# A change to a kernel

A Trainium2 kernel in raw Bass. Each change is traced through the code before it is run; then its result is given, and at the end why.

## The inputs

From the reference program:

~~~python
D_MODEL = 1024
BATCH = 1
SEQ = 512
DEPTH = 1
HEAD_DIM = 64
ATTN_HEADS = 8
ATTN_W = ATTN_HEADS * HEAD_DIM
CONV_W = 256
MEM_HEADS = 4
MEM_W = MEM_HEADS * HEAD_DIM
MIX_W = ATTN_W + CONV_W + MEM_W
N_MEM = 256
DILATED_PATTERNS = ((128, 1), (512, 4), (2048, 16))
ROPE_THETA = 500000.0
ROT_DIM = HEAD_DIM // 4
CONV_K = 31
FFN_CONV_K = 3
D_FF = 2816
IN_COLS = 3 * ATTN_W + 2 * CONV_W + MEM_W
SPLITS = (ATTN_W, 2 * ATTN_W, 3 * ATTN_W, 3 * ATTN_W + 2 * CONV_W)
NORM_EPS = 1e-6
NEG_INF = -1e30
DEPTH_2 = 2
FOX_HEADS = 8
NSA_HEADS = 8
NSA_KV_HEADS = 2
NSA_GROUP = NSA_HEADS // NSA_KV_HEADS
CMP_BLOCK = 32
CMP_STRIDE = 16
CMP_HIDDEN = 4 * HEAD_DIM
SEL_BLOCK = 64
SEL_TOPK = 16
WINDOW = 512
Q_BLOCK = 128
ROPE_DIM = HEAD_DIM // 4
D_FF_2 = 4 * D_MODEL
RMS_EPS = 1e-6
FORGET_BIAS_INIT = 3.0
FORCE_SCORE = 1e6
NEG_BIG = -1e30
FOX_W = FOX_HEADS * HEAD_DIM
NSA_W = NSA_HEADS * HEAD_DIM
KV_W = NSA_KV_HEADS * HEAD_DIM
D_IN = sum(SPLITS_2)
def setup_inputs(seed=0):
    out = dict(first_inputs(seed))
    for name, value in second_inputs(seed + 1).items():
        if name != "x":
            out[name + "_2"] = value
    return out
def setup_inputs(seed=0):
    import zlib
    import numpy as np
    out = dict(_drawn_inputs(seed))
    spreads = {}
    factors = {'mix_norm_g': 6.98,
     'mem_norm_g': 8.0,
     'q_norm_g': 8.0,
     'k_norm_g': 8.0,
     'mq_norm_g': 8.0,
     'mk_norm_g': 8.0,
     'conv_dw_b': 4.167,
     'conv_ln_g': 6.126,
     'conv_ln_b': 7.287,
     'ffn_norm_g': 3.717,
     'ffn_dw_b': 3.722,
     'norm_mix_2': 7.44,
     'b_forget_2': 5.378,
     'cmp_pos_2': 8.0,
     'cmp_b1_2': 8.0,
     'cmp_b2_2': 8.0,
     'norm_mlp_2': 3.831,
     'norm_final_2': 2.867}
    for name, (base, spread) in spreads.items():
        noise = np.random.default_rng([zlib.crc32(name.encode()), seed]).standard_normal(out[name].shape)
        drawn = base * np.exp(spread * noise) if base else spread * noise
        out[name] = __import__('jax').numpy.asarray(drawn.astype(out[name].dtype))
    for name, factor in factors.items():
        out[name] = (out[name] * factor).astype(out[name].dtype)
    return out
~~~

## The kernel

This version passes the check below. Parts that the changes do not touch are left out, as marked.

~~~python
import numpy as np
import concourse.bass as bass
from concourse import mybir
from contextlib import ExitStack
P = 128
S = 512
D = 1024
DC = D // P
HD = 64
NMEM = 256
CONV_K, CONV_W = 31, 256
HALO = CONV_K // 2
FF1, FF2 = 2816, 4096
LAYERS = 2
CMP_LEN, CMP_STEP = 32, 16
NCMP = (S - CMP_LEN) // CMP_STEP + 1
EPS = 1e-6
BIG = 1e30
TT = S // P
RING = 3
# ... lines 21 to 38 left out
def build(nc, xT, memT, positions, wstream, params, fconst, bconst, lncount, trig2, out):
# ... lines 40 to 43 left out
    with ctx:
        KIB = 1024
        base = 16512
        def at(name, shape, dtype, offset):
            return nc.alloc_sbuf_tensor_at(name, [P, *shape], dtype, offset=base + offset)
        def sem(name):
            return ctx.enter_context(nc.semaphore(name))
# ... lines 51 to 56 left out
        R = 84 * KIB
        T = R + 88 * KIB
# ... lines 59 to 86 left out
        qa = at("qa", [4, S], f32, R)
        ka = at("ka", [4, 2, S], f32, R + 8 * KIB)
        va = at("va", [TT, 512], f32, R + 24 * KIB)
        qb = at("qb", [4, S], f32, R + 32 * KIB)
        ksw = at("ksw", [2, 2, S], f32, R + 40 * KIB)
        vsw = at("vsw", [2, TT, P], f32, R + 48 * KIB)
        kc = at("kc", [2, NCMP], f32, R + 52 * KIB)
        vbd = at("vbd", [2, 256], f32, R + 52 * KIB + 512)
        hidc = at("hidc", [2, 2, 62], f32, R + 54 * KIB + 512)
        gates = at("gates", [TT, 24], f32, R + 55 * KIB + 512)
        c3 = at("c3", [S], bf16, R + 56 * KIB)
        lf = at("lf", [TT, 8], f32, R + 57 * KIB)
        fgs = at("fgs", [S], f32, R + 57 * KIB + 128)
        z32 = at("z32", [3, TT, 32], f32, R + 59 * KIB + 256)
# ... lines 101 to 105 left out
        cs2 = at("cs2", [2, S], f32, R + 82 * KIB)
        sg = at("sg", [2 * DC, S], f32, R)
# ... lines 108 to 119 left out
        tmp = at("tmp", [3, S], f32, T + 8 * KIB)
        t1 = at("t1", [S], f32, T + 14 * KIB)
# ... lines 122 to 130 left out
        Q = T + 16 * KIB
        par = at("par", [NPAR], f32, Q)
        Q += (NPAR * 4 + 31) // 32 * 32
        fc = at("fc", [5 * P + S + 32], f32, Q)
        Q += (5 * P + S + 32) * 4
        bc = at("bc", [2 * P + 4 * 248 + 8 * P], bf16, Q)
        Q += (2 * P + 4 * 248 + 8 * P) * 2
        neg_g = at("neg_g", [2], f32, Q)
        zero = at("zero", [1], f32, Q + 32 + 1024 + 512)
# ... lines 140 to 146 stand in the diff
        identb, causal = bc[:, 0:P], bc[:, P:2 * P]
        cmask = bc[:, 2 * P:2 * P + 4 * 248].rearrange("p (t n) -> p t n", t=4)
        headsel = bc[:, 2 * P + 4 * 248:].rearrange("p (h n) -> p h n", h=8)
        def pcol(name, i=0, n=1):
            a = PAR[name][0] + i
            return par[:, a:a + n]
        ps = [ctx.enter_context(nc.psum_tensor(f"bank{i}", [P, S], f32)) for i in range(8)]
        w_loaded = [sem(f"w_loaded{i}") for i in range(RING)]
        zero_set, w_rounded, w_split, blocks_done = sem("zero_set"), sem("w_rounded"), sem("w_split"), sem("blocks_done")
        x_loaded = [sem(f"x_loaded{n}") for n in range(4)]
        mem_loaded, par_loaded, mask_loaded, pos_loaded, lnc_loaded = (
            sem(n) for n in ("mem_loaded", "par_loaded", "mask_loaded", "pos_loaded", "lnc_loaded"))
# ... lines 159 to 165 stand in the diff
        rotated, roped, v_turned, v_kept = sem("rotated"), sem("roped"), sem("v_turned"), sem("v_kept")
        trig_angle, trig_ready = sem("trig_angle"), sem("trig_ready")
        scored, row_min, row_exp, p_turned, p_kept, pv_done, o_kept = (
            sem(n) for n in ("scored", "row_min", "row_exp", "p_turned", "p_kept", "pv_done", "o_kept"))
        conv_taps, ln_sum, ln_centred, ln_sq, ln_rt, ln_full, ln_hi, ln_lo = (
            sem(n) for n in ("conv_taps", "ln_sum", "ln_centred", "ln_sq", "ln_rt", "ln_full", "ln_hi", "ln_lo"))
        o_turned, o_hi, o_lo = sem("o_turned"), sem("o_hi"), sem("o_lo")
        ff_lin, ff_silu, ff_full, ff_sq, ff_hi, ff_lo = (
            sem(n) for n in ("ff_lin", "ff_silu", "ff_full", "ff_sq", "ff_hi", "ff_lo"))
        mix_full, mix_rounded, mix_split = sem("mix_full"), sem("mix_rounded"), sem("mix_split")
        fg_turned, fg_abs, fg_exp, fg_log, fg_cum, fg_parts = (
            sem(n) for n in ("fg_turned", "fg_abs", "fg_exp", "fg_log", "fg_cum", "fg_parts"))
        cmp_full, cmp_out, cmp_biased, cmp_rot, cmp_kept = (
            sem(n) for n in ("cmp_full", "cmp_out", "cmp_biased", "cmp_rot", "cmp_kept"))
        c_scored, c_shift, c_exp, c_prob, c_turned, c_kept, c_pv, c_o = (
            sem(n) for n in ("c_scored", "c_shift", "c_exp", "c_prob", "c_turned", "c_kept", "c_pv", "c_o"))
# ... lines 182 to 189 stand in the diff
            taken[who] += 1
            tiles.append((kind, i, block, n, len(tiles) % 4 if bank is None else bank, who, taken[who]))
            return len(tiles) - 1
        IN1 = []
        for kind, i in (("ga", 0), ("gg", 0), ("ga", 1), ("gg", 1), *(("q", c) for c in range(4)),
                        *(("k", c) for c in range(4)), ("qm", 0), ("qm", 1), ("km", 0), ("km", 1),
                        *(("v", c) for c in range(4)), ("vm", 0), ("vm", 1)):
            IN1.append(tile(kind, i, B_IN1 + len(IN1), 1))
# ... lines 198 to 204 stand in the diff
        for l in range(LAYERS):
            o = B_L + l * LAYER_BLOCKS
            ph = {"in": [tile(k, i, o + IN2 + n, 1) for n, (k, i) in enumerate(HEAD2)]}
            for n, four in enumerate(TURN2):
                c = o + TURNS + 6 * n
                ph["in"].append(tile("w1", n, c, 2))
                ph["in"] += [tile(k, i, c + 2 + m, 1) for m, (k, i) in enumerate(four)]
            ph["cmp"] = [t for t in ph["in"] if tiles[t][0] == "w1"]
            ph["gates"] = [tile("sig", n, o + GATES + n, 1, 3) for n in range(16)]
            ph["mix"] = [[tile(k, m, o + BOTH + m, 1, 2 * (m % 3) + n) for n, k in enumerate(("fox", "nsa"))]
                         for m in range(DC)]
            ph["out"] = [tile("add", m, o + OUT2 + m, 1) for m in range(DC)]
            for half in range(2):
                u = o + UPDOWN + 32 * half
# ... lines 219 to 231 stand in the diff
        U1 = [("b1", h, t) for h in range(8) for t in range(TT)] + [("mem", h, t) for h in range(4) for t in range(TT)]
        UF = [("fox", h, t) for h in range(8) for t in range(TT)]
        UN = [(k, h, t) for k in ("sel", "win") for h in range(8) for t in range(TT)]
        units, FIRST = list(U1), {"b1": 0}
        for l in range(LAYERS):
# ... lines 237 to 241 left out
        def width(u):
            kind, _, t = units[u][:3]
# ... lines 244 to 252 left out
        def _(sp):
# ... lines 254 to 258 left out
            def load(slot, b, unsplit_before=False):
                if unsplit_before:
                    sp.wait_ge(blocks_done, b + (1 - RING))
                else:
                    sp.wait_ge(w_split, b + (1 - RING))
                sp.dma_start(w_raw[:, slot, :], wstream[b]).then_inc(w_loaded[slot], 16)
# ... lines 265 to 275 left out
        def _(pool):
# ... lines 277 to 290 left out
            for b0, b1 in RUNS:
# ... lines 292 to 296 left out
                if b1 < NBLOCKS:
                    with pool.Fori(0, 4) as turn:
                        for j in range(6):
                            slot, loads = (b1 + j) % RING, turn * 2 + ((b1 + j) // RING + 1)
# ... lines 301 to 308 left out
        def _(pe):
            last_on_bank = {}
            def linear(t, hi, lo, cols_, chunks, ready=None, first_chunk=0, last=True, base=0, part=None):
                kind, i, block_, n, bank, _, _ = tiles[t]
# ... lines 313 to 317 left out
                for c in range(c0, c1):
# ... lines 319 to 327 left out
                    mm = nc.tensor.matmul(ps[bank][:, 0:cols_], wl, a_h, start=False, stop=c == chunks - 1)
                    if last and (j == 7 or c == chunks - 1):
                        mm.then_inc(blocks_done, 1)
            def linear_w1(t):
                kind, n, block_, _, bank, _, _ = tiles[t]
                pe.wait_ge(*took(last_on_bank[bank]))
                last_on_bank[bank] = t
                for c in range(16):
# ... lines 336 to 338 left out
                    mm = nc.tensor.matmul(ps[bank][:, 0:2 * NCMP], w_raw[:, b_ % RING, j * P:(j + 1) * P],
# ... lines 340 to 342 left out
            def norm_mean(n, cols_=S):
                last = (DC - 1) % 2
                for part in range(2):
# ... lines 346 to 353 left out
                    src = sq[:, last, :] if part else acc[:, :]
                    for t in range(cols_ // P):
                        mm = nc.tensor.matmul(ps[7][:, t:t + 1], src[:, t * P:(t + 1) * P], mean1024[:, 0:1],
                                              start=part == t == 0, stop=part == 1 and t == cols_ // P - 1)
                mm.then_inc(norm_sum, 1)
            def norm_spread(n, cols_=S):
                pe.wait_ge(norm_ri, n + 1)
                for t in range(cols_ // P):
                    col = ri[:, t:t + 1]
                    mm = nc.tensor.matmul(ps[7][:, t * P:(t + 1) * P], bass.AP(col.tensor, col.offset, [col.ap[0], [0, P]]),
# ... lines 364 to 376 left out
            def turn_tile(src, bank, n, rows=P):
                for t in range(n):
                    mm = nc.tensor.transpose(ps[bank][:, t * rows:(t + 1) * rows], src[0:rows, t * P:(t + 1) * P],
                                             ident[0:rows, 0:rows])
                return mm
# ... lines 382 to 385 left out
            def turn_out(src, bank):
                for t in range(TT):
                    mm = nc.tensor.transpose(ps[bank][:, t * P:(t + 1) * P], src[:, t, :], ident)
                mm.then_inc(o_turned, 1)
            def attend(u0, u1, gates_from=None, gate_tiles=()):
                for i in range(u0, u1 + 4):
                    if i < u1:
                        kind, h, t = units[i][:3]
                        bank, w = ps[i % 3], width(i)
# ... lines 395 to 404 left out
                        mm = nc.tensor.matmul(bank[:, 0:w], q_, k_, start=True, stop=plain)
                        if kind == "fox":
                            nc.tensor.matmul(bank[:, 0:w], headsel[0:96, h, :], c3[0:96, 0:w], start=False, stop=False)
                        if not plain:
                            mm = nc.tensor.matmul(bank[:, t * P:w], identb, causal, start=False, stop=True)
                        mm.then_inc(scored, 1)
                    j = i - 2
                    if u0 <= j < u1:
                        pe.wait_ge(row_exp, j + 1)
                        for c in range(width(j) // P):
                            mm = nc.tensor.transpose(ps[4 + j % 2 * 1][:, c * P:(c + 1) * P],
# ... lines 416 to 418 left out
                    if j >= u0:
# ... lines 420 to 425 left out
                        for c in range(n):
# ... lines 427 to 434 left out
                            mm = nc.tensor.matmul(ps[6 + j % 2][:, 0:HD], pT[:, j % 3, c * P:(c + 1) * P], v_,
# ... lines 436 to 446 left out
                    if gates_from is not None and i >= u1:
                        c = i - u1
                        if c == 3:
                            pe.wait_ge(*took(gate_tiles[-1]))
                        turn_out(oa[:, :, c * P:(c + 1) * P], turn_bank(u1, c))
            def between1(i):
                if i == LN_AT:
                    pe.wait_ge(conv_taps, 2 * CONV_K)
                    for c in range(2):
                        mm = nc.tensor.matmul(ps[3][:, :], mean256, conv_acc[:, c, :], start=c == 0, stop=c == 1)
                    mm.then_inc(ln_sum, 1)
                if i == LN_AT + 2:
                    pe.wait_ge(ln_centred, 2)
                    for c in range(2):
                        pe.wait_ge(ln_sq, c + 1)
                        mm = nc.tensor.matmul(ps[3][:, :], mean256, sqc[:, c, :], start=c == 0, stop=c == 1)
                    mm.then_inc(ln_sum, 1)
                if i in TURN_AT:
# ... lines 465 to 470 left out
                    for t in range(TT):
                        mm = nc.tensor.transpose(ps[3][:, t * P:(t + 1) * P], o1[:, t, c * P:(c + 1) * P], ident)
                    mm.then_inc(o_turned, 1)
            def compressed(u0, n):
                t, step = n // 8, n % 8
                done = TT * LIN_OF[u0] + t
                if step == 1:
                    if t == 0:
                        pe.wait_ge(cmp_kept, 2 * (LIN_OF[u0] + 1))
                        pe.wait_ge(*took(last_on_bank[3]))
# ... lines 481 to 489 stand in the diff
                    for g in range(2):
                        mm = nc.tensor.transpose(ps[3][:, g * P:(g + 1) * P],
                                                 cprob[:, 4 * g:4 * g + 4, :].rearrange("p a b -> p (a b)"), ident)
                    mm.then_inc(c_turned, 1)
                if step == 6:
                    pe.wait_ge(c_kept, done + 1)
                    for g in range(2):
                        mm = nc.tensor.matmul(ps[3][:, g * 256:(g + 1) * 256], cprobT[:, g * P:(g + 1) * P],
                                              vbd[:, g, :], start=True, stop=True)
                    mm.then_inc(c_pv, 1)
            def turn_outputs(n0, sources):
                for n, src in enumerate(sources):
# ... lines 502 to 504 left out
                    for t in range(TT):
                        mm = nc.tensor.transpose(ps[4 + n % 2][:, t * P:(t + 1) * P], src[:, t, :], ident)
                    mm.then_inc(o_turned, 1)
# ... lines 508 to 570 left out
            roped_n, v_done, turned = len(rope_n), len(v_n), 6
            for l in range(LAYERS):
                ph = LIN[l]
                jobs = ph["in"]
                for i in range(len(jobs) + 2):
                    if i == 0:
                        pe.wait_ge(mask_loaded, 16)
                    if i < len(jobs) and tiles[jobs[i]][0] == "w1":
                        if tiles[jobs[i]][1] % 2 == 0:
                            pe.wait_ge(cmp_full, 2 * l + tiles[jobs[i]][1] // 2 + 1)
                        linear_w1(jobs[i])
                    elif i == 0:
                        linear_pair(jobs[0], jobs[1], (norm_lo, DC * (3 + 2 * l)), 3 + 2 * l)
                    elif 1 < i < len(jobs):
                        linear(jobs[i], hn_hi, hn_lo, S, DC)
                    if 0 <= i - 1 < len(jobs):
# ... lines 587 to 593 stand in the diff
                            pe.wait_ge(*took(t))
# ... lines 595 to 604 stand in the diff
                                                  start=t == 0, stop=t == TT - 1)
                        mm.then_inc(fg_cum, 1)
                pe.wait_ge(*took(ph["cmp"][1]))
                pe.wait_ge(fg_parts, l + 1)
                for g in range(2):
                    for f in range(2):
                        mm = nc.tensor.matmul(ps[4][:, g * NCMP:(g + 1) * NCMP], pcol(f"w2_k{l}", f * P, P),
                                              hidc[:, 0, f, g * NCMP:(g + 1) * NCMP], start=f == 0, stop=f == 1)
                mm.then_inc(cmp_out, 1)
                pe.wait_ge(*took(ph["cmp"][3]))
                pe.wait_ge(v_kept, v_done)
                for g in range(2):
                    for f in range(2):
                        mm = nc.tensor.matmul(ps[6][0:NCMP, g * HD:(g + 1) * HD], hidc[:, 1, f, g * NCMP:(g + 1) * NCMP],
                                              pcol(f"w2_v{l}", f * HD, HD), start=f == 0, stop=f == 1)
                mm.then_inc(cmp_out, 1)
                pe.wait_ge(cmp_biased, l + 1)
                pe.wait_ge(roped, roped_n)
                nc.tensor.matmul(ps[5][:, 0:2 * NCMP], rot, t1[:, 0:2 * NCMP], start=True,
                                 stop=True).then_inc(cmp_rot, 1)
                for n in (0, 1, 2):
                    pe.wait_ge(*took(last_on_bank[n]))
# ... lines 627 to 654 left out
        def _(act):
# ... lines 656 to 659 left out
            def norm(n, src, hi, cols_=S):
                for c in range(DC):
# ... lines 662 to 669 left out
                    A(sq[:, c % 2, 0:cols_], src[:, c, :], ACT.Square).then_inc(norm_sq, 1)
# ... lines 671 to 676 left out
                for c in range(DC):
                    act.wait_ge(norm_full, DC * n + c + 1)
                    A(hi[:, c, :], tmp[:, c % 3, 0:cols_], ACT.Copy).then_inc(norm_hi, 1)
            def norm_ahead(n, ts_):
                for c in range(DC):
                    act.wait_ge(dve_took, tiles[ts_[c]][6])
                    A(hn_hi[:, c, :], x[:, c, :], ACT.Identity, scale=pcol(NORM_G[n], c)).then_inc(norm_hi, 1)
# ... lines 684 to 689 left out
                A(rt[:, 0:TT], ps[7][:, 0:TT], ACT.Sqrt, bias=pcol("eps")).then_inc(norm_rt, 1)
                act.wait_ge(norm_row, n + 1)
                A(rs[:, :], ps[7][:, :], ACT.Copy).then_inc(rs_kept, 1)
            def attend(u0, u1, gates_from=None, gate_tiles=()):
                for i in range(u0, u1 + 2):
                    if u0 == 0:
                        between1(i)
                    elif i < gates_from:
# ... lines 698 to 708 stand in the diff
                        act.wait_ge(p_turned, j + 1)
                        A(pT[:, j % 3, 0:w], ps[4 + j % 2][:, 0:w], ACT.Copy).then_inc(p_kept, 1)
                    if i < u1:
                        kind, w = units[i][0], width(i)
                        act.wait_ge(row_min, i + 1)
                        src = srow[:, i % 2, :] if kind == "b1" else ps[i % 3][:, 0:w]
                        A(prow[:, i % 3, 0:w], src, ACT.Exp, scale=-1.0, bias=cols[:, 0, i % 64:i % 64 + 1],
                          accum_out=cols[:, 1, i % 64:i % 64 + 1]).then_inc(row_exp, 1)
            def between1(i):
# ... lines 718 to 724 left out
                if i - 1 in TURN_AT:
                    c = TURN_AT.index(i - 1)
                    act.wait_ge(o_turned, c + 1)
                    A(mix_hi[:, c, :], ps[3][:, :], ACT.Copy).then_inc(o_hi, 1)
            def compressed(u0, n):
                t, step = n // 8, n % 8
                done = TT * LIN_OF[u0] + t
                if step == 3:
# ... lines 733 to 735 left out
                    A(cprob[:, :, 0:NCMP], crow[:, 0:8 * NCMP].rearrange("p (h n) -> p h n", h=8), ACT.Exp,
                      scale=-1.0).then_inc(c_exp, 1)
# ... lines 738 to 761 left out
            for i in range(len(IN1) + 1):
                if i < len(IN1):
                    t = IN1[i]
                    kind, _, _, _, bank = tiles[t][:5]
# ... lines 766 to 779 left out
                if i >= 1:
                    t = IN1[i - 1]
                    kind, idx = tiles[t][:2]
# ... lines 783 to 796 left out
            for c in range(2):
# ... lines 798 to 800 left out
                A(mix_hi[:, 4 + c, :], lny[:, c, :], ACT.Copy).then_inc(ln_hi, 1)
            keep_turned(4, [mix_hi[:, c, :] for c in (6, 7)], (4, 5))
            norm_ahead(2, OUT1)
            for j in range(22 + 1):
                for k in range(2):
                    if j < 22:
                        t = UP1[2 * j + k]
                        ch = j + 22 * k
                        act.wait_ge(rs_applied, SCALED[t])
# ... lines 810 to 814 left out
                    if p_ >= 0 and k == 0:
                        act.wait_ge(*took(UP1[2 * p_]))
                        A(yrow[:, (2 * p_) % 4, :], yrow[:, (2 * p_) % 4, :], ACT.Silu).then_inc(ff_silu, 1)
                    if p_ >= 0 and k == 1:
                        act.wait_ge(ff_full, p_ + 1)
                        A(hid1_hi[:, p_, :], tmp[:, p_ % 3, :], ACT.Copy).then_inc(ff_hi, 1)
            roped_n, v_done, turned = 8, 6, 6
            for l in range(LAYERS):
                ph = LIN[l]
                norm_ahead(3 + 2 * l, LIN[0]["down1"] if l else DN1)
                act.dma_start(cs2[:, :, :], trig2).then_inc(trig2_loaded, 16)
                jobs = ph["in"]
                for i in range(len(jobs) + 1):
# ... lines 828 to 843 stand in the diff
                        elif kind == "v":
                            vi = v_done + idx
                            act.wait_ge(v_turned, vi - 1)
                            A(sq[:, vi % 2, :], src[:, :], ACT.Copy).then_inc(act_took, 1)
                        elif kind == "gate":
                            A(fgs[0:32, :], src[0:32, :], ACT.Identity, bias=par[0:32, PAR[f"fgate_b{l}"][0]:PAR[f"fgate_b{l}"][0] + 1]).then_inc(act_took, 1)
                        elif kind in ("qr", "kr"):
# ... lines 851 to 857 stand in the diff
                            for g in range(2):
                                A(cmp_t[0:64, g, :], src[64 * g:64 * g + 64, :], ACT.Copy)
                                ins = A(cmp_t[64:128, g, 0:S - 1], src[64 * g:64 * g + 64, 1:S], ACT.Copy)
                            ins.then_inc(act_took, 1)
                    if i >= 1:
                        t = jobs[i - 1]
                        kind, idx = tiles[t][:2]
                        if kind == "v":
                            vi = v_done + idx
# ... lines 867 to 875 stand in the diff
                u1 = FIRST["nsa", l] + len(UN)
                keep_turned(turned, [ya_hi[:, c, :] for c in range(4)] + [yn_hi[:, c, :] for c in range(4)],
                            [turn_bank(u1, c) for c in range(8)])
                turned += 8
                for m in range(DC):
                    act.wait_ge(mix_full, DC * l + m + 1)
                    A(mx_hi[:, m, :], tmp[:, m % 3, :], ACT.Copy, scale=0.5).then_inc(mix_rounded, 1)
                norm_ahead(4 + 2 * l, ph["out"])
                for half in range(2):
                    for i, t in enumerate(ph[f"up{half}"]):
                        n = 22 + 32 * l + 16 * half + i
                        act.wait_ge(*took(t))
                        act.wait_ge(ff_lo, n - 1)
                        if half and i == 0:
                            act.wait_ge(blocks_done, filled(ph["down0"][-1]))
                        A(sq[:, n % 2, :], tmp[:, n % 3, :], ACT.Square).then_inc(ff_sq, 1)
                        act.wait_ge(ff_sq, n - 21)
                        A(hid_hi[:, i, :], sq[:, n % 2, :], ACT.Copy).then_inc(ff_hi, 1)
# ... lines 894 to 899 left out
        def _(dve):
            V = nc.vector
            chain = [0]
            def link(ins):
                chain[0] += 1
                ins.then_inc(dve_chain, 1)
                dve.wait_ge(dve_chain, chain[0])
# ... lines 907 to 915 left out
            def scale(t):
                dve.wait_ge(blocks_done, filled(t))
                bank = ps[tiles[t][4]]
                V.tensor_tensor(bank[:, :], bank[:, :], rs[:, :], ALU.mult).then_inc(rs_applied, 1)
# ... lines 920 to 935 left out
            def conv_tap():
# ... lines 937 to 941 left out
                src, w = conv_in[:, c, k:k + S], pcol("conv_w", c * CONV_K + k)
# ... lines 943 to 949 left out
            def between1(i):
# ... lines 951 to 956 left out
                if i == LN_AT + 4:
                    dve.wait_ge(ln_rt, 1)
                    link(V.reciprocal(lni[:, :], lnr[:, :]))
                    for c in range(2):
                        V.scalar_tensor_tensor(out=lny[:, c, :], in0=conv_acc[:, c, :], scalar=pcol("ln_g", c),
                                               in1=lni[:, :], op0=ALU.mult, op1=ALU.mult).then_inc(ln_full, 1)
# ... lines 963 to 967 left out
            def compressed(u0, n):
# ... lines 969 to 978 left out
                if step == 3:
# ... lines 980 to 986 left out
                    V.tensor_tensor(cmpc[:, 3, t, :], cmpc[:, 2, t, :], gates[:, t, 0:22:3], ALU.mult).then_inc(c_prob, 1)
                if step == 7:
                    dve.wait_ge(c_pv, done + 1)
                    w_ = cmpc[:, 3, t, :]
                    wb = bass.AP(w_.tensor, w_.offset, [w_.ap[0], [1, 8], [0, HD]])
                    V.tensor_tensor(on[:, t, :].rearrange("p (h d) -> p h d", h=8),
                                    ps[3][:, :].rearrange("p (h d) -> p h d", h=8), wb, ALU.mult).then_inc(c_o, 1)
# ... lines 994 to 1000 stand in the diff
                        dve.wait_ge(scored, i + 1)
                        if kind == "b1":
                            if i - 2 >= u0:
                                dve.wait_ge(row_exp, i - 1)
                            V.tensor_tensor_reduce(out=srow[:, i % 2, :], in0=ps[i % 3][:, :], in1=lnc[:, t, :], scale=1.0,
                                                   scalar=3e38, op0=ALU.add, op1=ALU.min, accum_out=mn).then_inc(row_min, 1)
# ... lines 1007 to 1013 left out
                    if j >= u0:
# ... lines 1015 to 1019 left out
                        r, src = cols[:, 2, k:k + 1], ps[6 + j % 2][:, 0:HD]
# ... lines 1021 to 1023 left out
                        dve.wait_ge(pv_done, j + 1)
# ... lines 1025 to 1085 left out
            normed, roped_n = [], 0
# ... lines 1087 to 1090 left out
            for i in range(len(IN1) + 2):
# ... lines 1092 to 1095 left out
                if i < len(IN1) and tiles[IN1[i]][0] == "gg":
# ... lines 1097 to 1103 left out
                if 0 <= i - 1 < len(IN1) and IN1[i - 1] in normed:
                    t = IN1[i - 1]
                    kind, idx, _, _, bank = tiles[t][:5]
# ... lines 1107 to 1110 left out
                    src = ps[bank]
# ... lines 1112 to 1125 left out
                if 0 <= i - 2 < len(IN1) and IN1[i - 2] in rope_list:
                    t = IN1[i - 2]
                    kind, idx = tiles[t][:2]
                    n = rope_list.index(t)
                    a_ = tmp[:, n % 2, :]
# ... lines 1131 to 1151 left out
            for j in range(22 + 1):
                for k in range(2):
# ... lines 1154 to 1156 left out
                    if p_ >= 0 and k == 0:
                        dve.wait_ge(*took(UP1[2 * p_ + 1]))
                        dve.wait_ge(ff_silu, p_ + 1)
                        V.tensor_tensor(tmp[:, p_ % 3, :], yrow[:, (2 * p_) % 4, :], yrow[:, (2 * p_ + 1) % 4, :],
                                        ALU.mult).then_inc(ff_full, 1)
# ... lines 1162 to 1166 left out
                    if j < 22:
                        t = UP1[2 * j + k]
                        ch, y, src = j + 22 * k, yrow[:, (2 * j + k) % 4, :], ps[tiles[t][4]]
# ... lines 1170 to 1172 left out
                        V.scalar_tensor_tensor(out=y[:, 0:S - 1], in0=src[:, 1:S], scalar=pcol("ffn_w", 3 * ch + 2),
                                               in1=y[:, 0:S - 1], op0=ALU.mult, op1=ALU.add).then_inc(dve_took, 1)
            add_residual(DN1, 3)
            roped_n, turned = 8, 6
            for l in range(LAYERS):
                ph = LIN[l]
                dve.wait_ge(blocks_done, B_L + l * LAYER_BLOCKS)
                V.memset(ka[64:128, :, 0, :], 0.0)
                V.memset(ka[0:64, :, 1, :], 0.0)
                V.memset(ksw[64:128, :, 0, :], 0.0)
                V.memset(ksw[0:64, :, 1, :], 0.0)
                V.memset(kc[:, :, :], 0.0)
                V.memset(vbd[:, :, :], 0.0)
                link(V.memset(c3[:, :], 0.0))
# ... lines 1187 to 1196 stand in the diff
                        for g in range(2):
                            src = cmp_t[:, g, 0:1]
                            src = bass.AP(src.tensor, src.offset, [src.ap[0], [2, 16], [CMP_STEP, NCMP]])
                            d = cmp_g[:, kv, 0:16 * 62].rearrange("p (j g n) -> p j g n", j=16, g=2)[:, :, g, :]
                            pv = pcol(f"pos_{'kv'[kv]}{l}", 0, 16)
# ... lines 1202 to 1208 stand in the diff
                        zin = ps[4][:, 0:P].rearrange("p (t n) -> p t n", t=TT)
                        link(V.tensor_copy(z, zin))
                        link(V.tensor_copy(za, z))
                        V.scalar_tensor_tensor(out=za[:, :, 0:8], in0=z[:, :, 0:8], scalar=-1.0, in1=z[:, :, 0:8],
                                               op0=ALU.mult, op1=ALU.max).then_inc(fg_abs, 1)
                        link(V.tensor_scalar(mz, z[:, :, 0:8], 0.0, None, ALU.min))
                        dve.wait_ge(fg_exp, l + 1)
# ... lines 1216 to 1220 left out
                        link(V.tensor_tensor(s_, e8, w_, ALU.mult))
                        link(V.tensor_tensor(s2, s_, s_, ALU.mult))
                        link(V.tensor_scalar(p_, s2, 1.0 / 17, None, ALU.mult))
                        for k in (15, 13, 11, 9, 7, 5, 3):
                            link(V.scalar_tensor_tensor(out=p_, in0=p_, scalar=1.0 / k, in1=s2, op0=ALU.add, op1=ALU.mult))
# ... lines 1226 to 1232 stand in the diff
                        link(V.tensor_tensor(rt[0:8, :], cum, c3[0:8, :], ALU.subtract))
                        link(V.tensor_copy(mid_b[0:8, :], rt[0:8, :]))
                        V.tensor_copy(c3[32:40, :], mid_b[0:8, :])
                        link(V.tensor_tensor(t1[0:8, :], rt[0:8, :], mid_b[0:8, :], ALU.subtract))
# ... lines 1237 to 1254 stand in the diff
                dve.wait_ge(cmp_out, 2 * l + 1)
                V.tensor_scalar(t1[:, 0:62], ps[4][:, 0:62], pcol(f"b2_k{l}"), None, ALU.add).then_inc(cmp_biased, 1)
                dve.wait_ge(cmp_out, 2 * l + 2)
                a_ = PAR[f"b2_v{l}"][0]
                link(V.tensor_tensor(tmp[0:NCMP, 2, 0:P], ps[6][0:NCMP, 0:P], par[0:NCMP, a_:a_ + P], ALU.add))
                for r in range(4):
                    ins = V.tensor_copy(vbd[32 * r:32 * r + NCMP, :, r * HD:(r + 1) * HD],
                                        tmp[0:NCMP, 2, 0:P].rearrange("p (g d) -> p g d", g=2))
# ... lines 1263 to 1269 stand in the diff
                    rows = slice(64 * g, 64 * g + 64)
                    ins = V.tensor_tensor(kc[rows, g, :], tmp[rows, 0, sl], tmp[rows, 1, sl], ALU.add)
                ins.then_inc(cmp_kept, 1)
                dve.wait_ge(cmp_kept, 2 * (l + 1))
                link(V.memset(cprob[:, :, NCMP:32], 0.0))
                u1 = FIRST["nsa", l] + len(UN)
                attend(FIRST["fox", l], u1, FIRST["nsa", l], ph["gates"])
# ... lines 1277 to 1282 stand in the diff
                    if m:
                        dve.wait_ge(mix_full, DC * l + m)
                    V.scalar_tensor_tensor(out=mt[:, 0, :], in0=sg[:, 2 * m, :], scalar=1.0, in1=ps[tiles[fox_][4]][:, :],
                                           op0=ALU.add, op1=ALU.mult).then_inc(dve_took, 1)
                    V.scalar_tensor_tensor(out=mt[:, 1, :], in0=sg[:, 2 * m + 1, :], scalar=1.0, in1=ps[tiles[nsa_][4]][:, :],
                                           op0=ALU.add, op1=ALU.mult).then_inc(dve_took, 1)
                    dve.wait_ge(*took(nsa_))
                    V.tensor_tensor(tmp[:, m % 3, :], mt[:, 0, :], mt[:, 1, :], ALU.add).then_inc(mix_full, 1)
# ... lines 1291 to 1296 left out
                dve.wait_ge(rs_kept, 3 + 2 * l)
                for half in range(2):
                    up = ph[f"up{half}"]
                    for i in range(len(up) + 1):
                        n = 22 + 32 * l + 16 * half + i
                        if i < len(up):
                            dve.wait_ge(blocks_done, filled(up[i]))
                            if n >= 25:
                                dve.wait_ge(ff_sq, n - 24)
                            V.scalar_tensor_tensor(out=tmp[:, n % 3, :], in0=ps[tiles[up[i]][4]][:, :], scalar=0.0,
                                                   in1=rs[:, :], op0=ALU.max, op1=ALU.mult).then_inc(dve_took, 1)
# ... lines 1308 to 1313 left out
def _blocks(w, chunks=8):
    k, m = w.shape
    kc_, mt_ = k // P, m // P
    w = w.reshape(kc_, P, mt_, P).transpose(2, 1, 0, 3)
    pad = -kc_ % 8
    if pad:
        w = np.concatenate([w, np.zeros((mt_, P, pad, P), w.dtype)], axis=2)
    return w.reshape(mt_, P, (kc_ + pad) // 8, 1024).transpose(0, 2, 1, 3).reshape(-1, P, 1024)
def _stream(i):
# ... lines 1323 to 1327 left out
    out += [_blocks(up), _blocks(i["w_down"][0])]
    for l in range(LAYERS):
        w = i["w_in_2"][l]
        cut = np.cumsum([512, 512, 512, 8, 512, 768, 24, D])
        q_a, k_a, v_a, f_a, q_b, kv_b, g_b, ga, gb = np.split(w, cut, axis=1)
# ... lines 1333 to 1339 stand in the diff
        for n, a in enumerate((q_a, v_a, q_b, tail)):
            out += [w1[n], _blocks(a)]
        out.append(np.stack([_blocks(ga), _blocks(gb)], axis=1).reshape(-1, P, 1024))
        out.append(_blocks(np.concatenate([i["w_o_fox_2"][l], i["w_o_nsa_2"][l]], axis=0)))
        out.append(_blocks(i["w_out_2"][l]))
# ... lines 1345 to 1352 left out
        at, w = PAR[name]
# ... lines 1354 to 1379 left out
        for n, kv in enumerate("kv"):
# ... lines 1381 to 1444 left out
~~~

## The check

Each version is built for the chip and then run in the instruction-level simulator with its race detector on. The run must end, and the outputs must be finite and agree with the reference within bounds. A version can fail by a data race, a semaphore race, a deadlock, NaN or inf, wrong values, a read of memory that it has not written, or a refusal by the build. The simulator fills memory that was never written with NaN and refuses most reads of bytes that still belong to an earlier tile.

## Change 1, to the kernel above

~~~diff
--- before.py
+++ after.py
@@ -140,7 +140,8 @@
         cols = at("cols", [4, 64], f32, Q + 32)
         cmpc = at("cmpc", [4, TT, 8], f32, Q + 32 + 1024)
         rs = at("rs", [S], f32, Q + 64 + 1024 + 512)
-        assert base + Q + 64 + 1024 + 512 + 2048 <= nc.sbuf_usable_end
+        csc = at("csc", [2, 32], f32, Q + 64 + 1024 + 512 + 2048)
+        assert base + Q + 64 + 1024 + 512 + 2048 + 256 <= nc.sbuf_usable_end
         ident, rot, headmean, mean1024, mean256 = (fc[:, i * P:(i + 1) * P] for i in range(5))
         tri = fc[:, 5 * P:5 * P + S]
         valid0 = fc[:, 5 * P + S:5 * P + S + NCMP]
@@ -159,7 +160,8 @@
         norm_sq, norm_sum, norm_rt, norm_full, norm_hi, norm_lo = (
             sem(n) for n in ("norm_sq", "norm_sum", "norm_rt", "norm_full", "norm_hi", "norm_lo"))
         norm_acc, norm_ri, norm_row = sem("norm_acc"), sem("norm_ri"), sem("norm_row")
-        rs_kept, rs_applied = sem("rs_kept"), sem("rs_applied")
+        csc_kept, trig_scaled = sem("csc_kept"), sem("trig_scaled")
+        rs_kept, rs_applied, rope_in, gated = sem("rs_kept"), sem("rs_applied"), sem("rope_in"), sem("gated")
         act_took, dve_took, dve_chain, act_chain = (
             sem(n) for n in ("act_took", "dve_took", "dve_chain", "act_chain"))
         qk_sq, qk_sum, qk_rt = sem("qk_sq"), sem("qk_sum"), sem("qk_rt")
@@ -182,8 +184,8 @@
         trig2_loaded, out_full, out_stored = sem("trig2_loaded"), sem("out_full"), sem("out_stored")
         tiles, taken = [], {"act": 0, "dve": 0}
         TAKER = {"q": "dve", "k": "dve", "qm": "dve", "km": "dve", "v": "act", "vm": "act", "ga": "dve",
-                 "gg": "act", "add": "dve", "fg": "dve", "fu": "dve", "cp": "act", "kz": "act",
-                 "gate": "act", "qr": "act", "kr": "act", "cmp": "act", "w1": "act", "sig": "act",
+                 "gg": "act", "add": "dve", "fg": "dve", "fu": "dve", "cp": "dve", "kz": "act",
+                 "gate": "act", "qr": "dve", "kr": "dve", "cmp": "act", "w1": "act", "sig": "dve",
                  "fox": "dve", "nsa": "dve", "relu": "dve"}
         def tile(kind, i, block, n, bank=None):
             who = TAKER[kind]
@@ -198,7 +200,7 @@
         OUT1 = [tile("add", m, B_OUT1 + m, 1) for m in range(DC)]
         UP1 = [tile(("fg", "fu")[i % 2], i // 2, B_UP1 + i, 1) for i in range(44)]
         DN1 = [tile("add", m, B_DOWN1 + DOWN1_BLOCKS * m, DOWN1_BLOCKS) for m in range(DC)]
-        HEAD2 = [("cmp", 0), ("cmp", 1), ("gate", 0)] + [("kz", i) for i in range(4)]
+        HEAD2 = [("gate", 0), ("kz", 0), ("cmp", 0), ("kz", 1), ("cmp", 1), ("kz", 2), ("kz", 3)]
         TURN2 = [[("cp", i) for i in range(4)], [("v", i) for i in range(4)], [("qr", i) for i in range(4)],
                  [("kr", 0), ("kr", 1), ("v", 4), ("v", 5)]]
         LIN = []
@@ -219,13 +221,15 @@
                 ph[f"up{half}"] = [tile("relu", i, u + i, 1) for i in range(16)]
                 ph[f"down{half}"] = [tile("add", m, u + 16 + 2 * m, 2) for m in range(DC)]
             LIN.append(ph)
+        def idx_of_rope(t):
+            return tiles[t][1] + (4 if tiles[t][0] == "kr" else 0)
         def filled(t):
             return tiles[t][2] + tiles[t][3]
         def took(t):
             return (act_took if tiles[t][5] == "act" else dve_took), tiles[t][6]
         NORM_AFTER = {2: OUT1, 3: DN1, 4: LIN[0]["out"], 5: LIN[0]["down1"], 6: LIN[1]["out"], 7: LIN[1]["down1"]}
         SCALED = {}
-        for t in UP1 + [t for ph in LIN for t in ph["in"] + ph["gates"] if tiles[t][0] != "w1"]:
+        for t in UP1 + [t for ph in LIN for t in ph["in"] if tiles[t][0] in ("gate", "kz", "cmp", "v")]:
             SCALED[t] = len(SCALED) + 1
         NORM_G = {0: "mix_g", 1: "mem_g", 2: "ffn_g", 3: "norm_mix0", 4: "norm_mlp0", 5: "norm_mix1",
                   6: "norm_mlp1", 7: "norm_final"}
@@ -481,9 +485,9 @@
                     else:
                         pe.wait_ge(c_o, done)
                     nc.tensor.matmul(ps[3][:, 0:8 * NCMP], identb, cmask[:, t, :], start=True, stop=False)
-                    for slot in range(8):
-                        mm = nc.tensor.matmul(ps[3][:, slot * NCMP:(slot + 1) * NCMP], qb[:, slot % 4, t * P:(t + 1) * P],
-                                              kc[:, slot // 4, :], start=False, stop=slot == 7)
+                    for pair in range(4):
+                        both = ps[3][:, 0:8 * NCMP].rearrange("p (g s n) -> p g s n", g=2, s=4)[:, :, pair, :]
+                        mm = nc.tensor.matmul(both, qb[:, pair, t * P:(t + 1) * P], kc[:, :, :], start=False, stop=pair == 3)
                     mm.then_inc(c_scored, 1)
                 if step == 4:
                     pe.wait_ge(c_prob, done + 1)
@@ -587,7 +591,7 @@
                         t = jobs[i - 1]
                         kind = tiles[t][0]
                         if kind in ("qr", "kr"):
-                            pe.wait_ge(*took(t))
+                            pe.wait_ge(rope_in, 6 * l + idx_of_rope(t) + 1)
                             rotate(roped_n, tmp[:, roped_n % 2, :])
                             roped_n += 1
                         if kind == "v":
@@ -595,10 +599,10 @@
                             pe.wait_ge(v_kept, v_done)
                             turn_tile(sq[:, v_done % 2, :], 6, TT).then_inc(v_turned, 1)
                             v_done += 1
-                        if kind == "gate":
-                            pe.wait_ge(*took(t))
-                            turn_tile(fgs[:, :], 4, TT, 32).then_inc(fg_turned, 1)
-                    if 0 <= i - 2 < len(jobs) and tiles[jobs[i - 2]][0] == "gate":
+                    if i == 2:
+                        pe.wait_ge(*took(jobs[0]))
+                        turn_tile(fgs[:, :], 4, TT, 32).then_inc(fg_turned, 1)
+                    if i == 4:
                         pe.wait_ge(fg_log, l + 1)
                         for t in range(TT):
                             mm = nc.tensor.matmul(ps[4][0:8, t * P:S], lf[:, t, :], tri[:, 0:S - t * P],
@@ -698,11 +702,8 @@
                         compressed(u0, i - u0)
                     g = None if gates_from is None else (i - gates_from) // 4 - 1
                     if g is not None and g >= 0 and (i - gates_from) % 4 == 0:
-                        t = gate_tiles[g]
-                        act.wait_ge(rs_applied, SCALED[t])
-                        if g == 0:
-                            act.wait_ge(pv_done, gates_from)
-                        A(sg[:, g, :], ps[3][:, :], ACT.Tanh, scale=0.5).then_inc(act_took, 1)
+                        act.wait_ge(*took(gate_tiles[g]))
+                        A(sg[:, g, :], sg[:, g, :], ACT.Tanh, scale=0.5).then_inc(gated, 1)
                     j = i - 2
                     if j >= u0:
                         w = width(j)
@@ -828,16 +829,14 @@
                     if i < len(jobs):
                         t = jobs[i]
                         kind, idx, _, _, bank = tiles[t][:5]
-                        if kind == "w1":
+                        if kind in ("w1", "qr", "kr"):
                             act.wait_ge(blocks_done, filled(t))
-                        else:
+                        elif kind != "cp":
                             act.wait_ge(rs_applied, SCALED[t])
                         src = ps[bank]
                         if kind == "w1":
                             A(hidc[:, idx // 2, idx % 2, :], src[:, 0:2 * NCMP], ACT.Gelu_apprx_tanh,
                               bias=pcol(f"b1_{'kv'[idx // 2]}{l}", idx % 2)).then_inc(act_took, 1)
-                        elif kind == "cp":
-                            A(qa[:, idx, :], src[:, :], ACT.Copy, scale=-0.125).then_inc(act_took, 1)
                         elif kind == "kz":
                             A(ka[0:64, idx, 0, :], src[0:64, :], ACT.Copy)
                             A(ka[64:128, idx, 1, :], src[64:128, :], ACT.Copy).then_inc(act_took, 1)
@@ -851,7 +850,7 @@
                             rn = roped_n + idx + (4 if kind == "kr" else 0)
                             act.wait_ge(roped, rn - 1)
                             A(tmp[:, rn % 2, :], src[:, :], ACT.Copy,
-                              scale=-0.125 if kind == "qr" else 1.0).then_inc(act_took, 1)
+                              scale=-0.125 if kind == "qr" else 1.0).then_inc(rope_in, 1)
                         elif kind == "cmp":
                             if idx:
                                 act.wait_ge(cmp_full, 2 * l + 1)
@@ -867,9 +866,9 @@
                             act.wait_ge(v_turned, vi + 1)
                             d = va[:, :, idx * P:(idx + 1) * P] if idx < 4 else vsw[:, idx - 4, :, :]
                             A(d, ps[6][:, :].rearrange("p (t n) -> p t n", n=P), ACT.Copy).then_inc(v_kept, 1)
-                        if kind == "gate":
-                            act.wait_ge(fg_abs, l + 1)
-                            A(z32[:, 2, :, :], z32[:, 1, :, :], ACT.Exp, scale=-1.0).then_inc(fg_exp, 1)
+                    if i == 3:
+                        act.wait_ge(fg_abs, l + 1)
+                        A(z32[:, 2, :, :], z32[:, 1, :, :], ACT.Exp, scale=-1.0).then_inc(fg_exp, 1)
                 roped_n += 6
                 v_done += 6
                 attend(FIRST["fox", l], FIRST["nsa", l] + len(UN), FIRST["nsa", l], ph["gates"])
@@ -994,7 +993,11 @@
             def attend(u0, u1, gates_from=None, gate_tiles=()):
                 for i in range(u0, u1 + 4):
                     if gates_from is not None and gates_from < i <= u1 and (i - gates_from) % 4 == 0:
-                        scale(gate_tiles[(i - gates_from) // 4 - 1])
+                        g = (i - gates_from) // 4 - 1
+                        if g == 0:
+                            dve.wait_ge(pv_done, gates_from)
+                        dve.wait_ge(blocks_done, filled(gate_tiles[g]))
+                        V.tensor_tensor(sg[:, g, :], ps[3][:, :], rs[:, :], ALU.mult).then_inc(dve_took, 1)
                     if i < u1:
                         kind, h, t = units[i][:3]
                         w, mn = width(i), cols[:, 0, i % 64:i % 64 + 1]
@@ -1187,10 +1190,20 @@
                 norm_inverse(3 + 2 * l)
                 jobs = ph["in"]
                 dve.wait_ge(trig2_loaded, 16 * (l + 1))
+                V.tensor_copy(csc[:, :, 0:NCMP],
+                              cs2[:, :, CMP_LEN - 1:CMP_LEN - 1 + CMP_STEP * (NCMP - 1) + 1:CMP_STEP]).then_inc(csc_kept, 1)
                 dve.wait_ge(rs_kept, 2 + 2 * l)
                 for i in range(len(jobs) + 2):
-                    if i < len(jobs) and tiles[jobs[i]][0] != "w1":
+                    if i < len(jobs) and jobs[i] in SCALED:
                         scale(jobs[i])
+                    if i < len(jobs) and tiles[jobs[i]][0] == "cp":
+                        dve.wait_ge(blocks_done, filled(jobs[i]))
+                        V.scalar_tensor_tensor(out=qa[:, tiles[jobs[i]][1], :], in0=ps[tiles[jobs[i]][4]][:, :], scalar=-0.125,
+                                               in1=rs[:, :], op0=ALU.mult, op1=ALU.mult).then_inc(dve_took, 1)
+                    if i == 9:
+                        dve.wait_ge(csc_kept, l + 1)
+                        for n in range(2):
+                            V.tensor_tensor(cs2[:, n, :], cs2[:, n, :], rs[:, :], ALU.mult).then_inc(trig_scaled, 1)
                     if i < len(jobs) and tiles[jobs[i]][0] == "cmp":
                         kv = tiles[jobs[i]][1]
                         dve.wait_ge(*took(jobs[i]))
@@ -1202,7 +1215,7 @@
                             pv = bass.AP(pv.tensor, pv.offset, [pv.ap[0], [1, 16], [0, NCMP]])
                             ins = V.tensor_tensor(d, src, pv, ALU.add)
                         ins.then_inc(cmp_full, 1)
-                    if 0 <= i - 1 < len(jobs) and tiles[jobs[i - 1]][0] == "gate":
+                    if i == 3:
                         dve.wait_ge(fg_turned, l + 1)
                         z, za, ze = z32[:, 0, :, :], z32[:, 1, :, :], z32[:, 2, :, :]
                         w_, s_, s2, p_, mz = (s8[:, n, :, :] for n in range(5))
@@ -1226,7 +1239,7 @@
                         link(V.scalar_tensor_tensor(out=p_, in0=p_, scalar=1.0, in1=s_, op0=ALU.add, op1=ALU.mult))
                         V.scalar_tensor_tensor(out=lf[:, :, :], in0=p_, scalar=-2.0, in1=mz, op0=ALU.mult,
                                                op1=ALU.add).then_inc(fg_log, 1)
-                    if 0 <= i - 2 < len(jobs) and tiles[jobs[i - 2]][0] == "gate":
+                    if i == 5:
                         dve.wait_ge(fg_cum, l + 1)
                         cum = ps[4][0:8, :]
                         link(V.tensor_copy(c3[0:8, :], cum))
@@ -1237,18 +1250,20 @@
                         V.tensor_copy(c3[64:72, :], t1[0:8, :]).then_inc(fg_parts, 1)
                     if 0 <= i - 2 < len(jobs) and tiles[jobs[i - 2]][0] in ("qr", "kr"):
                         t = jobs[i - 2]
-                        kind, idx = tiles[t][:2]
-                        a_ = tmp[:, roped_n % 2, :]
+                        kind, idx, _, _, bank = tiles[t][:5]
+                        dve.wait_ge(fg_parts, l + 1)
+                        dve.wait_ge(trig_scaled, 2 * (l + 1))
+                        dve.wait_ge(roped, roped_n)
                         dve.wait_ge(rotated, roped_n + 1)
-                        dve.wait_ge(fg_parts, l + 1)
-                        dve.wait_ge(roped, roped_n)
-                        link(V.tensor_tensor(t1[:, :], a_, cs2[:, 0, :], ALU.mult))
-                        link(V.tensor_tensor(a_, ps[5][:, :], cs2[:, 1, :], ALU.mult))
+                        V.scalar_tensor_tensor(out=t1[:, :], in0=ps[bank][:, :], scalar=-0.125 if kind == "qr" else 1.0,
+                                               in1=cs2[:, 0, :], op0=ALU.mult, op1=ALU.mult).then_inc(dve_took, 1)
+                        link(V.tensor_tensor(ps[5][:, :], ps[5][:, :], cs2[:, 1, :], ALU.mult))
+                        dve.wait_ge(*took(t))
                         if kind == "qr":
-                            V.tensor_tensor(qb[:, idx, :], t1[:, :], a_, ALU.add).then_inc(roped, 1)
+                            V.tensor_tensor(qb[:, idx, :], ps[5][:, :], t1[:, :], ALU.add).then_inc(roped, 1)
                         else:
-                            V.tensor_tensor(ksw[0:64, idx, 0, :], t1[0:64, :], tmp[0:64, roped_n % 2, :], ALU.add)
-                            V.tensor_tensor(ksw[64:128, idx, 1, :], t1[64:128, :], tmp[64:128, roped_n % 2, :],
+                            V.tensor_tensor(ksw[0:64, idx, 0, :], ps[5][0:64, :], t1[0:64, :], ALU.add)
+                            V.tensor_tensor(ksw[64:128, idx, 1, :], ps[5][64:128, :], t1[64:128, :],
                                             ALU.add).then_inc(roped, 1)
                         roped_n += 1
                 dve.wait_ge(roped, roped_n)
@@ -1263,7 +1278,7 @@
                 ins.then_inc(cmp_kept, 1)
                 dve.wait_ge(cmp_rot, l + 1)
                 for g in range(2):
-                    cs_ = [cs2[:, n, CMP_LEN - 1:CMP_LEN - 1 + CMP_STEP * (NCMP - 1) + 1:CMP_STEP] for n in range(2)]
+                    cs_ = [csc[:, n, 0:NCMP] for n in range(2)]
                     sl = slice(g * NCMP, (g + 1) * NCMP)
                     link(V.tensor_tensor(tmp[:, 0, sl], t1[:, sl], cs_[0], ALU.mult))
                     link(V.tensor_tensor(tmp[:, 1, sl], ps[5][:, sl], cs_[1], ALU.mult))
@@ -1277,6 +1292,7 @@
                 keep_turned(turned, [(ya_hi[:, c, :], ya_lo[:, c, :]) for c in range(4)]
                             + [(yn_hi[:, c, :], yn_lo[:, c, :]) for c in range(4)], [turn_bank(u1, c) for c in range(8)])
                 turned += 8
+                dve.wait_ge(gated, 2 * DC * (l + 1))
                 for m in range(DC):
                     fox_, nsa_ = ph["mix"][m]
                     dve.wait_ge(blocks_done, filled(fox_))
@@ -1333,7 +1349,8 @@
         fg = np.concatenate([f_a, g_b, np.zeros((D, P - 32), w.dtype)], axis=1)
         q_b = q_b.reshape(D, 2, 4, HD).transpose(0, 2, 1, 3).reshape(D, 512)
         kv = kv_b.reshape(D, 6, P)
-        out += [_blocks(a) for a in (kv[:, 0], kv[:, 1], fg, k_a)]
+        k_a = [k_a[:, c * P:(c + 1) * P] for c in range(4)]
+        out += [_blocks(a) for a in (fg, k_a[0], kv[:, 0], k_a[1], kv[:, 1], k_a[2], k_a[3])]
         w1 = [_blocks(a) for a in i["cmp_w1_2"][l]]
         w1 = [w1[0][:2], w1[0][2:], w1[1][:2], w1[1][2:]]
         tail = np.concatenate([kv[:, n] for n in (2, 4, 3, 5)], axis=1)
~~~

### Trace

1. The hunks in order.
- `csc` [2,32] f32 is added after `rs`, and the assert grows by 256 bytes.
- Semaphores `csc_kept`, `trig_scaled`, `rope_in`, `gated` are added.
- `TAKER`: `cp`, `qr`, `kr`, `sig` move from act to dve.
- `HEAD2` is reordered. `idx_of_rope` is added. For the layers' tiles, `SCALED` is restricted to gate, kz, cmp, v.
- PE: the compressed scores use 4 matmuls of 62 columns. Rotation waits on `rope_in`. Gate turning is fixed at i==2 and the cumulative sum at i==4.
- ACT: tanh works in place on `sg`. The cp branch is gone. qr/kr copy raw PSUM. The fg exponential moves to i==3.
- DVE: it writes `sg` and `qa`, copies `csc`, scales `cs2` at i==9, does fg at i==3 and i==5, ropes through ps[5], reads `csc` for kc, and waits on `gated`.
- Host: the stream order changes.

2. Space. `rs` is at Q+1600 and is 2048 bytes, so it ends at Q+3648, where `csc` starts and takes 2*32*4 = 256. `zero` at Q+1568 is clear of both. Before `par`, 16512 + 188*1024 = 209024; adding 4736, 4544, 3648 and 256 gives 222208, plus `par`. NPAR is in omitted lines, so the total cannot be closed; 224 KiB is 229376, which leaves 7168 bytes, or 1792 columns. The visible names (w2_k, w2_v, b2_v over two layers are 1024 columns; conv, ffn and norm columns add a few hundred) stay below that. No overflow is shown.

3. Does the stream match the new jobs? `HEAD2` is gate, kz0, cmp0, kz1, cmp1, kz2, kz3. The host emits fg, k_a[0], kv0, k_a[1], kv1, k_a[2], k_a[3]. Each is [1024,128], one block. They agree, seven blocks as before.

4. Taken counts. In layer order the dve tiles are cp×4, qr×4, kr×2, then sig×16, mix, out, and the up and down tiles. DVE increments `dve_took` for cp at its own i (8..11), for qr at i-2 (jobs 18..21 at 20..23), and for kr at jobs 23 and 24, taken at 25 and 26. Sig follows in `attend`. That is creation order. The act tiles (gate, kz, cmp, w1, v) also increment in job order. `rs_applied` counts `scale` calls; `jobs[i] in SCALED` selects exactly the numbered tiles, and sig no longer calls `scale`. Counts agree.

5. The fg chain at layer 0. ACT at i=0 fills `fgs`. PE at i=2 issues jobs[2], waits `took(jobs[0])`, and turns into bank 4. DVE at i=3 scales jobs[3], waits `fg_turned`, and raises `fg_abs`. ACT at i=3 takes jobs[3] first, whose scale DVE already issued, then waits `fg_abs` and raises `fg_exp`. DVE ends with `fg_log`. PE at i=4 issues jobs[4], waits `fg_log`, and raises `fg_cum`. DVE at i=5 waits `fg_cum`. No cycle. Bank 4: `zin` is copied under `link` before `fg_log`, so the overwrite by the cumulative sum is ordered.
cmp: ACT fills `cmp_t` at i=2 and DVE reads it, raising `cmp_full` 2l+1. ACT at i=4 waits that before refilling, and DVE raises 2l+2 at i=4. The first w1 is job 7. Closed.

6. Could `cs2` be scaled under a reader? `csc` copies columns 31, 47, …, 511 (31 of them) after `trig2_loaded`. At i==9 DVE waits `csc_kept` l+1 and multiplies by `rs`. Ropes begin at i=20 behind `trig_scaled` 2(l+1). kc uses the unscaled `csc`, right because cmp tiles were already scaled by `rs`. Only columns 0..30 of `csc` are read, and all were written. `rs` is constant over partitions in each column, so scaling after the partition rotation gives the same value.

7. Rope data. ACT for qr waits `blocks_done` and `roped` rn-1, then copies raw PSUM times -0.125 to `tmp[:, rn % 2]`. For rn=10 that requires rope 8, the slot's last user, to have finished. PE waits `rope_in` 6l+idx+1: 1..4 for qr, 5 and 6 for kr in layer 0, 7..12 in layer 1. DVE waits `rotated`, so ACT's read of the source bank is over before DVE reads it; no bank collision. The first product takes -0.125 for qr and 1 for kr. It has one PSUM input and `cs2`. Then ps[5] is multiplied in place in fp32. The Trainium skill's page "PSUM — Partial Sum Buffer" allows at most one PSUM tensor input and 4-byte VectorE writes; both products and the final adds (`ps[5]` with `t1`) keep to it. The page "VectorE: DVE Perf Modes" warns that same-engine read after write needs a semaphore: `link` covers ps[5], and `dve.wait_ge(*took(t))` covers `t1`. The next `t1` write waits `roped`.

8. Could PE overwrite ps[5] during the longer in-place use? `rotate`'s body is in omitted lines. `roped` rises only on the final add, and the printed `cmp_rot` matmul waits `roped` at its full count. The old code also read ps[5] just before `roped`. No printed line exposes a conflict.

9. Bank release later than before: PE's jobs[22] needs jobs[18]'s bank. DVE takes 18 at i=20, needing the rotation PE issued at i=19 and ACT's copy at i=18. PE reaches i=22 after these. No deadlock.

10. `qa` is now written by DVE. Fox scores are preceded by `took(last_on_bank[n])` for banks 0, 1, 2. The last four jobs, kr0, kr1, v4, v5, occupy four distinct banks, so at least one kr is covered, and its `dve_took` count exceeds every cp. One v is covered too, which orders `ka`. Closed.

11. Gates. `sg` covers R to R+32 KiB, over `qa`, `ka`, `va`; `qb` starts at R+32 KiB. DVE at i=gates_from+4 waits `pv_done >= gates_from`, so all fox reads are over, then `blocks_done`, then writes sg[0]. ACT at the same i waits `dve_took`, applies tanh in place and raises `gated`. g=15 falls at i=u1, inside both loops (64 units). ACT no longer reads bank 3; PE's `took(gate_tiles[-1])` follows the dve reader. Mix waits `gated` 16(l+1): 16, then 32. `rs` is rewritten only after the out tiles' `dve_took`. ACT's dropped `pv_done` wait is inherited through DVE.

12. Compressed scores: `both` is [128,2,31] with g stride 124 and pair offset 31, matching slot = 4g+pair; `kc[:, :, :]` is [128,2,31] with the opposite rows zeroed. The mask matmul starts the 248 columns, the four add, and stop falls on pair 3. The output stays in one bank. Equal to the old sum.

13. No fault was found. The riskiest new access is the DVE read of the raw qr/kr bank beside ACT's copy, with ps[5] rewritten in place; `dve.wait_ge(rotated, roped_n + 1)` closes the first, and `link` with `roped` the second. The remaining doubt is the unseen NPAR and the bodies of `rotate` and `linear_pair`. The forecast is a pass.

Verdict before the run: it passes the check (chance of passing: 85 in 100).

### Result

The version passed the check. It also gave the right result on a Trainium2 chip.

## Why change 1 passed

A near version failed with a data race:

~~~text
PsumBankConflict: PSUM bank conflict (core 0): PE WRITE(bank0) and the earlier DVE READ(bank0) both use PSUM bank 0, partitions 0-31, and nothing orders them: the earlier instruction is DVE instruction #651 and engine PE is only synchronized with DVE instructions through #650.
[cut]
~~~

From that version to this one:

~~~diff
--- before.py
+++ after.py
@@ -1255,7 +1255,7 @@
                         dve.wait_ge(trig_scaled, 2 * (l + 1))
                         dve.wait_ge(roped, roped_n)
+                        dve.wait_ge(rotated, roped_n + 1)
                         V.scalar_tensor_tensor(out=t1[:, :], in0=ps[bank][:, :], scalar=-0.125 if kind == "qr" else 1.0,
                                                in1=cs2[:, 0, :], op0=ALU.mult, op1=ALU.mult).then_inc(dve_took, 1)
-                        dve.wait_ge(rotated, roped_n + 1)
                         link(V.tensor_tensor(ps[5][:, :], ps[5][:, :], cs2[:, 1, :], ALU.mult))
                         dve.wait_ge(*took(t))
~~~

The riskiest place is the rope's first product, where DVE now reads the raw `qr`/`kr` bank directly. These tiles are no longer in `SCALED`, so `scale`, with its `dve.wait_ge(blocks_done, filled(t))`, no longer runs for them. The printed order comes through a chain: ACT waits `blocks_done`, copies the bank and raises `rope_in`. PE waits `rope_in` and rotates, and DVE waits `dve.wait_ge(rotated, roped_n + 1)` before reading `ps[bank]`. That one line puts the read after both PE's fill and ACT's copy.

The near version placed that wait after the product. For a layer's first `qr` tile, `trig_scaled`, `fg_parts` and `roped` say nothing about whether the new tile is filled, so DVE could read too early. The message fits: a PE write of bank 0 and an earlier DVE read of it, unordered. The likely pair is layer 0's first `qr` tile. There are 22 + 8 + 44 + 8 = 82 earlier tiles, and it is job 18, so tile 100, and 100 % 4 = 0. A later refill of the bank is a less likely partner, since the read raises `dve_took`.

The rule is that a bank's write and read on two engines need an order. It comes from the message, and the Trainium skill's page "PSUM — Partial Sum Buffer" agrees.

The trace in hindsight. The forecast was right. Step 7 decided it: it follows `blocks_done`, ACT's copy, `rope_in` and `rotated` to the DVE read, and step 13 names that wait as the closing line. Both stress ACT's copy. Neither says outright that the same wait also keeps the read behind PE's fill, the order the near version most likely lost. 

Step 2 rested on the unseen NPAR, step 8 on the unseen body of `rotate`. Step 11's claim that "`rs` is rewritten only after the out tiles' `dve_took`" can be read from `norm_ahead` and its call with `ph["out"]`. The pass settles for the simulator that the space suffices and that no conflict on ps[5] or `rs` was reported. The separate chip run gave the right result.

To carry over. When a reader of a PSUM bank moves to another engine and its fill wait goes with the old path, find the wait ahead of the new read that implies the fill, and check it precedes the first instruction that touches the bank rather than only a later one.
